# A change to a kernel

A Trainium2 kernel in raw Bass. Each change is traced through the code before it is run; then its result is given, and at the end why.

## The inputs

From the reference program:

~~~python
D_MODEL = 1024
BATCH = 1
SEQ = 256
DEPTH = 1
D_RNN = 1024
RNN_BLOCKS = 8
RNN_BLOCK_W = D_RNN // RNN_BLOCKS
CONV_W = 4
LRU_C = 8.0
N_HEADS = 8
HEAD_DIM = 128
D_ATTN = N_HEADS * HEAD_DIM
ROT_DIM = HEAD_DIM // 4
ROPE_THETA = 500000.0
DILATED_GROUPS = ((128, 1), (512, 4), (2048, 16))
NEG_INF = -1e30
IN_WIDTHS = (D_RNN, D_RNN, D_ATTN, D_ATTN, D_ATTN, D_ATTN, D_MODEL, D_MODEL)
D_IN = sum(IN_WIDTHS)
IN_SPLITS = [int(s) for s in np.cumsum(IN_WIDTHS)[:-1]]
NORM_EPS = 1e-6
DEPTH_2 = 2
PLE_DIM = 256
D_FF = 2816
EPS = 1e-6
ROPE_THETA_2 = 10000.0
RET_THETA = 10000.0
N_NORMS = 7
A_HEADS = 4
A_DK = 128
A_DV = 128
A_CHUNK = 64
B_Q_HEADS = 8
B_KV_HEADS = 2
B_HEAD_DIM = 64
B_WINDOW = 128
B_BLOCK = 128
C_HEADS = 4
C_DK = 256
C_DV = 512
C_CHUNK = 128
N_EVEN = (DEPTH_2 + 1) // 2
N_ODD = DEPTH_2 // 2
A_KW = A_HEADS * A_DK
A_VW = A_HEADS * A_DV
B_QW = B_Q_HEADS * B_HEAD_DIM
B_KW = B_KV_HEADS * B_HEAD_DIM
EVEN_IN = 2 * A_KW + 2 * A_VW + B_QW + 2 * B_KW
def setup_inputs(seed=0):
    out = dict(first_inputs(seed))
    for name, value in second_inputs(seed + 1).items():
        if name != "x":
            out[name + "_2"] = value
    return out
def setup_inputs(seed=0):
    import zlib
    import numpy as np
    out = dict(_drawn_inputs(seed))
    spreads = {}
    factors = {'g_norm': 8.0,
     'b_mod': 4.484,
     'b_gate': 27.388,
     'conv_b': 7.419,
     'b_a': 63.762,
     'b_x': 50.495,
     'hgrn_lb_2': 6.031}
    for name, (base, spread) in spreads.items():
        noise = np.random.default_rng([zlib.crc32(name.encode()), seed]).standard_normal(out[name].shape)
        drawn = base * np.exp(spread * noise) if base else spread * noise
        out[name] = __import__('jax').numpy.asarray(drawn.astype(out[name].dtype))
    for name, factor in factors.items():
        out[name] = (out[name] * factor).astype(out[name].dtype)
    return out
~~~

## The kernel

This version passes the check below. Parts that the changes do not touch are left out, as marked.

~~~python
import math
from contextlib import ExitStack
import numpy as np
import concourse.bass as bass
from concourse import mybir
from concourse.alu_op_type import AluOpType as ALU
F32 = mybir.dt.float32
F32R = mybir.dt.float32r
I32 = mybir.dt.int32
ACT = mybir.ActivationFunctionType
AX_X = mybir.AxisListType.X
P = 128
SEQ, D = 256, 1024
TOK = SEQ // P
KC = D // P
UNIT = 2048
RING = 4
BANK = 512
# ... lines 19 to 22 left out
CONV_W = 4
# ... lines 24 to 27 left out
FF_LOOPS = (FF_LAST - FF_FIRST) // 2 - 1
FF_CHUNKS = FF // P
PLE = 256
A_HEADS, A_CHUNK = 4, 64
B_HEADS, B_HD, B_KV = 8, 64, 2
C_HEADS, C_DK, C_DV = 4, 256, 512
FREQ1, FREQB, FREQC = ROT1 // 2, B_HD // 2, C_DK // 2
FREQS = FREQ1 + FREQB + FREQC
ROPE1 = slice(0, FREQ1)
ROPEB = slice(FREQ1, FREQ1 + FREQB)
ROPEC = slice(FREQ1 + FREQB, FREQS)
# ... lines 39 to 42 left out
U_EVEN_OUT, U_EVEN, U_ODD_IN, U_ODD_OUT = 4, 17, 24, 8
U_TOTAL = U_IN + U_OUT + 4 * (U_FFN_IN + U_FFN_OUT) + U_EVEN + U_ODD_IN + U_ODD_OUT + 2 * 4
# ... lines 45 to 63 left out
SWA_MIXES = (15, 17, 20, 22)
ODD_Q, ODD_K, ODD_G0, ODD_G1, ODD_V0, ODD_V1, ODD_O0, ODD_O1 = range(8)
RET_TURNS, RET_MIXES = (43, 48, 52, 57), (38, 43, 48, 52)
# ... lines 67 to 72 stand in the diff
    COL[_name] = _at
    _at += _n
N_COLS = _at
SETUP = N_COLS + 8 + FREQS + P
def build(nc, io):
    with ExitStack() as ctx:
        def sem(name):
            return ctx.enter_context(nc.semaphore(name))
        base = [(nc.sbuf_usable_end - nc.sbuf_bytes_remaining + 31) // 32 * 32]
        def placed(name, shape, dtype, at):
            return nc.alloc_sbuf_tensor_at(name, shape, dtype, offset=at)
        def sb(name, shape, dtype=F32):
            at = base[0]
            base[0] += (4 * int(np.prod(shape[1:])) + 31) // 32 * 32
            assert base[0] <= nc.sbuf_usable_end, (name, base[0], nc.sbuf_usable_end)
            return placed(name, shape, dtype, at)
# ... lines 89 to 91 left out
        mod_raw = placed("mod_raw", [P, N_MOD1, UNIT], F32, base[0] - 8 * RING * UNIT)
# ... lines 93 to 96 left out
        g_at = base[0]
        gpre = sb("gpre", [P, D])
        gpost = sb("gpost", [P, D])
        bgate = placed("bgate", [P, 2 * D], F32, g_at)
# ... lines 101 to 107 left out
        lb = sb("lb", [P, A_HEADS])
        om_lb = sb("om_lb", [P, A_HEADS])
        lb_m1 = sb("lb_m1", [P, A_HEADS])
        pos_f = sb("pos_f", [P, 4])
        mhalf = sb("mhalf", [P, A_HEADS])
        pre_ss = sb("pre_ss", [P, TOK])
        pre_ms = sb("pre_ms", [P, TOK])
        pre_rs = sb("pre_rs", [P, TOK])
# ... lines 116 to 129 left out
        setup_at = base[0]
        setup = placed("setup", [P, SETUP], F32, setup_at)
        cols, ident = setup[:, 0:N_COLS], setup[:, N_COLS + 8:SETUP - FREQS]
        pos_i, invf = setup[:, N_COLS:N_COLS + 8].bitcast(I32), setup[:, SETUP - FREQS:]
        base[0] += 4 * (SETUP - FREQS)
        const_at = base[0]
# ... lines 136 to 138 left out
        sink_b = sb("sink_b", [P, B_HEADS])
        onorm_a = sb("onorm_a", [P, P])
        nsink = sb("nsink", [P, B_HEADS])
# ... lines 142 to 147 stand in the diff
        qk_at = base[0]
        qT = sb("qT", [P, HEADS, SEQ])
        kT = sb("kT", [P, HEADS, SEQ])
        sgr = placed("sgr", [P, TOK, D], F32, qk_at)
        sga = placed("sga", [P, TOK, D], F32, qk_at + 4 * TOK * D)
        ang = placed("ang", [P, TOK, FREQS], F32, qk_at)
        trn = placed("trn", [P, TOK, FREQS], F32, qk_at + 4 * TOK * FREQS)
        red = placed("red", [P, TOK, FREQS], F32, qk_at + 8 * TOK * FREQS)
        mod_more = placed("mod_more", [P, 2, UNIT], F32, base[0] - 4 * TOK * D)
        v1 = sb("v1", [P, TOK, D])
        yat_at = base[0]
        yat = sb("yat", [P, TOK, D])
        mod_part = placed("mod_part", [P, 2 * D], F32, yat_at)
        sz_at = base[0]
        sz = sb("sz", [P, KC, SEQ])
        full = placed("full", [P, KC, SEQ], F32, sz_at)
# ... lines 164 to 166 left out
        ig_at = base[0]
        ig = sb("ig", [P, 4, SEQ])
        rope1_a = placed("rope1_a", [P, HEADS, 2, FREQ1], F32, yat_at)
        rope1_b = placed("rope1_b", [P, HEADS, 2, FREQ1], F32, yat_at + 8 * HEADS * FREQ1)
        gate_b = placed("gate_b", [P, D], F32, ig_at)
        w_ax_at = base[0]
        w_ax = sb("w_ax", [P, 2, 2, 4, P])
        s1_at = base[0]
        s1 = sb("s1", [P, 2, 3 * P])
        pos_row = placed("pos_row", [P, SEQ], I32, s1_at)
        gate_part = placed("gate_part", [P, D], F32, w_ax_at)
# ... lines 178 to 182 left out
        base[0] = pool_at
        pp1_at = nc.sbuf_usable_end // 128 * 128 - 4 * TOK * D
        pp = [sb("pp0", [P, TOK, D]),
              placed("pp1", [P, TOK, D], F32, pp1_at)]
# ... lines 187 to 192 left out
        assert base[0] <= pp1_at
        base[0] = pool_at
        base[0] = pool_at + 4 * TOK * D
        kk = sb("kk", [P, A_HEADS, SEQ])
        qsT = sb("qsT", [P, A_HEADS, SEQ])
        rope_at = base[0]
        eb = sb("eb", [P, A_HEADS, SEQ])
        ebd = sb("ebd", [P, A_HEADS, SEQ])
        ropeb_a = placed("ropeb_a", [P, B_HEADS + B_KV, 2, FREQB], F32, rope_at)
        ropeb_b = placed("ropeb_b", [P, B_HEADS + B_KV, 2, FREQB], F32, rope_at + 4 * D)
        ks_at = base[0]
        ks = sb("ks", [P, A_HEADS, SEQ])
        va = sb("va", [P, TOK, BANK])
        sga2 = sb("sga2", [P, TOK, A_HEADS, P])
        ymix_at = base[0]
        ymix = sb("ymix", [P, TOK, D])
        att_a = sb("att_a", [P, A_HEADS, 3 * P])
        kx_at = base[0]
        s2 = sb("s2", [P, 4, 3 * P])
        pt2 = sb("pt2", [P, 2, 3 * P])
        kx = placed("kx", [P, A_HEADS, SEQ], F32, kx_at)
        ky = placed("ky", [P, A_HEADS, P], F32, kx_at + 4 * A_HEADS * SEQ)
        kz = placed("kz", [P, A_HEADS, P], F32, kx_at + 4 * A_HEADS * (SEQ + P))
# ... lines 216 to 218 left out
        assert base[0] <= pp1_at, (base[0], pp1_at)
        fT = placed("fT", [P, A_HEADS, SEQ], F32, pp1_at)
        ff = placed("ff", [P, A_HEADS, SEQ], F32, pp1_at + 4 * A_HEADS * SEQ)
        pT = [placed("pT0", [P, 2, SEQ], F32, pp1_at), placed("pT1", [P, 2, SEQ], F32, ks_at)]
        pT_hi = [placed("pT0_hi", [P, 2, SEQ], F32R, pp1_at + 8 * SEQ), placed("pT1_hi", [P, 2, SEQ], F32R, ymix_at)]
        pT_lo = [placed("pT0_lo", [P, 2, SEQ], F32R, pp1_at + 16 * SEQ),
                 placed("pT1_lo", [P, 2, SEQ], F32R, ymix_at + 4 * D)]
        base[0] = pool_at
        qcT = sb("qcT", [P, KC, SEQ])
# ... lines 228 to 238 stand in the diff
        setup_loaded = sem("setup_loaded")
        x_loaded = [sem(f"x_loaded{t}") for t in range(TOK)]
        block1_loaded = sem("block1_loaded")
# ... lines 242 to 260 left out
        acc_free = [sem(f"acc_free{t}") for t in range(TOK)]
# ... lines 262 to 283 left out
        probs_ready, probs_turned, probs_moved = sem("probs_ready"), sem("probs_turned"), sem("probs_moved")
        mixed, mixed_read = sem("mixed"), sem("mixed_read")
        gate_zeroed, gate_bias = sem("gate_zeroed"), sem("gate_bias")
# ... lines 287 to 292 stand in the diff
        ea_ready, ebd_in, keys_ready = sem("ea_ready"), sem("ebd_in"), sem("keys_ready")
        sink_in, sink_exp = sem("sink_in"), sem("sink_exp")
        even_consts, swa_scored, swa_max, swa_p = sem("even_consts"), sem("swa_scored"), sem("swa_max"), sem("swa_p")
# ... lines 296 to 302 left out
        def lanes(t):
            return slice(P * t, P * t + P)
        def wait_rest(engine, u, it=None):
            engine.wait_ge(lo_ready, u + 1 if it is None else it * RING + (u + 1))
        def mod_source(half, r):
            pair, part = r // 2, slice(D * (r % 2), D * (r % 2) + D)
            if half == 0:
                return mod_raw[:, pair, part]
            return mod_raw[:, RING + 2 + pair, part] if pair < 2 else mod_more[:, pair - 2, part]
# ... lines 312 to 325 left out
        def _(act):
            n = {"u": 0, "e": [0, 0], "first": 0, "used": 0, "tb": 0, "ss": 0, "h": 0, "ple": 0, "mix": 0, "pre": 0,
                 "scaled": 0, "made": 0}
            def hi(times=1, it=None):
                for _ in range(times):
# ... lines 331 to 341 left out
                    act.activation(whi[:, u % RING, :], raw[:, u % RING, :], ACT.Copy).then_inc(hi_ready, 1)
            def sums(t, units=RING, it=None):
                n["e"][t] += 1
                if t == 0:
                    n["first"] += 1
                    act.wait_ge(first_sums, n["first"] if it is None else it + n["first"])
# ... lines 348 to 367 left out
            def feed(dst, t, parts=2):
                for i in range(parts):
                    b = next_turn()
                    act.activation(dst[:, 4 * i:4 * i + 4, lanes(t)],
                                   turn[:, b, :].rearrange("p (c s) -> p c s", c=4), ACT.Copy).then_inc(fed_hi, 1)
# ... lines 373 to 377 left out
            def first_rows():
                act.wait_ge(rstd_ready, 1)
                act.activation(xn[:, 0, :], h[:, 0, :], ACT.Copy, scale=rs[:, 0:1]).then_inc(x_staged[0], 1)
            def first_feed(half, t):
# ... lines 382 to 390 left out
                part = (slice(None), slice(4 * half, 4 * half + 4), lanes(t))
                act.activation(feed_hi[part], full[part], ACT.Copy).then_inc(fed_hi, 1)
# ... lines 393 to 406 left out
            def block1_sums(g, t):
                if g in (G_Q, G_K):
                    sums(t)
                    act.activation(xn[:, t, :], acc[t][:, :], ACT.Copy).then_inc(acc_free[t], 1)
                elif g == G_V:
                    sums(t)
                    act.activation(v1[:, t, :], acc[t][:, :], ACT.Copy).then_inc(acc_free[t], 1)
                elif g in (G_XZ0, G_XZ1):
                    sums(t)
                    act.activation(xn[:, t, 0:BANK], acc[t][:, 0:BANK], ACT.Copy).then_inc(staged_act, 1)
# ... lines 417 to 425 left out
                elif g == G_OA:
                    sums(t)
                    act.wait_ge(rnn_out, 2)
                    act.activation(feed_hi[:, :, lanes(t)], sz[:, :, lanes(t)], ACT.Copy).then_inc(rnn_fed_hi, 1)
# ... lines 430 to 435 left out
            def block1_turned(g, t):
                if g in (G_Q, G_K):
# ... lines 438 to 440 left out
                    act.activation(dst[:, 4:8, lanes(t)], turn[:, b, :].rearrange("p (c s) -> p c s", c=4),
                                   ACT.Copy).then_inc(moved[b], 1)
                elif g in (G_XZ0, G_XZ1):
# ... lines 444 to 446 left out
                    act.activation(xr[:, :, CONV_W - 1 + P * t:CONV_W - 1 + P * t + P],
                                   turn[:, b, :].rearrange("p (c s) -> p c s", c=4), ACT.Copy).then_inc(moved[b], 1)
                    n["tb"] += 1
                    if t == TOK - 1:
# ... lines 451 to 453 left out
                        for c in range(4):
                            f = 4 * half + c
                            act.activation(xc[:, c, :], xr[:, c, CONV_W - 1:], ACT.Identity,
                                           bias=cols[:, COL["conv_b"] + f:COL["conv_b"] + f + 1],
                                           scale=cols[:, COL["conv_w"] + 8 * (CONV_W - 1) + f:
# ... lines 459 to 461 left out
            def gates(half, which):
# ... lines 463 to 473 left out
                if which == 1:
# ... lines 475 to 478 left out
                    for c in range(4):
                        act.activation(xr[:, c, CONV_W - 1:], rg[:, c, :], ACT.Tanh,
                                       scale=sp8[:, 4 * half + c:4 * half + c + 1]).then_inc(tanh_done, 1)
            def decays(half):
                act.wait_ge(tanh_done, 4 * half + 4)
                for c in range(4):
                    act.activation(rg[:, c, :], rg[:, c, :], ACT.Exp,
                                   scale=nsp8[:, 4 * half + c:4 * half + c + 1]).then_inc(
# ... lines 487 to 498 left out
            for s in range(SLOTS + 1):
# ... lines 500 to 528 left out
                if s == PARAMETERS_SLOT:
                    act.wait_ge(lam_abs, 1)
                    act.activation(tiny[:, 2, :], tiny[:, 1, :], ACT.Exp, scale=-1.0).then_inc(lam_exp, 1)
                    act.wait_ge(lam_abs, 2)
                    act.activation(lb[:, :], tiny[:, 9, 0:A_HEADS], ACT.Sigmoid).then_inc(lb_ready, 1)
# ... lines 534 to 551 left out
            def embed(layer):
                act.wait_ge(ple_loaded, 16 * (layer + 1))
                act.activation(pT_hi[layer][:, :, :], pT[layer][:, :, :], ACT.Copy).then_inc(ple_hi, 1)
            def ffn(second, layer):
                def silu(t, it=None):
                    sums(t, it=it)
                    act.activation(sgl[:, t, :, :], acc[t][:, :].rearrange("p (i n) -> p i n", i=2)[:, :, 0:256],
                                   ACT.Silu, scale=pre_rs[:, t:t + 1]).then_inc(silu_done, 1)
                def hidden(t):
                    b = next_turn()
                    act.activation(hid_hi[:, 0:4, lanes(t)], turn[:, b, :].rearrange("p (c s) -> p c s", c=4),
                                   ACT.Copy).then_inc(fed_hi, 1)
# ... lines 564 to 567 left out
                def tile_rest(c, it=None):
                    n["e"][c] += 1
                    if c == 0:
                        n["first"] += 1
                        act.wait_ge(first_sums, n["first"] if it is None else it * 2 + n["first"])
# ... lines 573 to 576 left out
                    act.activation(sgl[:, c, :, :], both[:, :, 1, :], ACT.Copy).then_inc(rest_copied, 1)
                def tile_hi(j, it=None):
                    n["made"] += 1
                    act.wait_ge(hid_made, n["made"] if it is None else it * 2 + n["made"])
                    at = slice(2 * j, 2 * j + 2) if it is None else bass.ds(it * 4 + 2 * j, 2)
                    act.activation(hid_hi[:, at, :], hid[:, :, 0, :], ACT.Copy).then_inc(fed_hi, 1)
# ... lines 583 to 633 left out
                n.update(u=start["u"] + RING * FF_LOOPS, used=start["used"] + RING * FF_LOOPS,
                         first=start["first"] + 2 * FF_LOOPS, scaled=start["scaled"] + 2 * FF_LOOPS,
                         made=start["made"] + 2 * FF_LOOPS, e=[k + 2 * FF_LOOPS for k in start["e"]])
# ... lines 637 to 694 left out
            def mixer_end(units, junk):
                for t in range(TOK):
                    sums(t, units)
                    square_sum(acc[t][:, :], xn[:, t, :])
                    if t == 0:
                        hi()
                        feed(feed_hi, 0)
                    after_h()
                    pre_square(t, junk[t])
                    if t == 0:
                        hi(3)
            def even():
                act.wait_ge(even_loaded, 16 * 5)
                act.activation(bias_r[:, :], bias_b[:, :], ACT.Copy).then_inc(even_consts, 1)
                act.activation(ident_r[:, :], ident[:, :], ACT.Copy).then_inc(even_consts, 1)
# ... lines 710 to 720 left out
                def evacuate_swa(t):
                    pre_scale(t)
                    sums(t, units=3)
                    act.activation(vb[:, t, :], acc[t][:, BANK + P:BANK + 2 * P], ACT.Identity,
                                   scale=pre_rs[:, t:t + 1]).then_inc(v_ready, 1)
                    act.activation(xn[:, t, 0:BANK + P], acc[t][:, 0:BANK + P], ACT.Identity,
                                   scale=pre_rs[:, t:t + 1]).then_inc(acc_free[t], 1)
                def forget_query(t):
                    sums(t)
                    act.activation(xn[:, t, 0:BANK], acc[t][:, 0:BANK], ACT.Identity,
                                   scale=pre_rs[:, t:t + 1]).then_inc(staged_act, 1)
                    act.activation(xn[:, t, BANK:D], acc[t][:, BANK:D], ACT.Identity,
                                   scale=pre_rs[:, t:t + 1]).then_inc(acc_free[t], 1)
                def values(t):
# ... lines 735 to 737 left out
                    act.activation(sga2[:, t, :, :], acc[t][:, BANK:D].rearrange("p (a d) -> p a d", a=A_HEADS),
                                   ACT.Identity, scale=pre_rs[:, t:t + 1]).then_inc(acc_free[t], 1)
                def probs(k):
                    act.wait_ge(swa_max, k + 1)
                    for j in range(2):
                        i, s = k + 4 * j, 2 * (k % 2) + j
                        act.activation(s2[:, s, 0:P], aux[:, j, 0:P], ACT.Exp, bias=nm[:, i, 0:1],
                                       scale=B_HD ** -0.5, accum_out=den[:, i, 0:1])
                        last = act.activation(s2[:, s, P:], aux[:, j, P:3 * P], ACT.Exp, bias=nm[:, i, 1:2],
                                              scale=B_HD ** -0.5, accum_out=den[:, i, 1:2])
# ... lines 748 to 750 left out
                def probs_turned(k):
                    if k:
                        act.wait_ge(swa_mixed, 2 * k)
                    for j in range(2):
                        b = arrived(f"p{k + 4 * j}")
                        act.activation(pt2[:, j, :], turn[:, b, 0:3 * P], ACT.Copy).then_inc(pt_ready, 1)
                def fed(name, chunk, t):
                    b = arrived(name)
                    act.activation(feed_hi[:, chunk:chunk + 4, lanes(t)],
                                   turn[:, b, :].rearrange("p (c s) -> p c s", c=4), ACT.Copy).then_inc(fed_hi, 1)
# ... lines 761 to 793 left out
                for a in range(A_HEADS):
                    act.activation(ff[:, a, :], fT[:, a, :], ACT.Ln, scale=om_lb[:, a:a + 1],
# ... lines 796 to 800 left out
                act.activation(ks[:, :, :], fT[:, :, :], ACT.Exp, scale=-1.0).then_inc(ea_ready, 1)
# ... lines 802 to 811 left out
                act.activation(pp[1][:, 0, :], acc[0][:, :], ACT.Copy).then_inc(acc_free[0], 1)
# ... lines 813 to 818 left out
                act.activation(pp[1][:, 1, :], acc[1][:, :], ACT.Copy).then_inc(acc_free[1], 1)
# ... lines 820 to 834 left out
                sums(1, units=U_EVEN_OUT)
                square_sum(acc[1][:, :], xn[:, 1, :])
                hi()
# ... lines 838 to 843 stand in the diff
                def evacuate(g, t):
                    if g == ODD_Q:
                        pre_scale(t)
                    sums(t)
                    heads = acc[t][:, :].rearrange("p (a d) -> p a d", a=2)
                    if g in (ODD_Q, ODD_K):
                        act.activation(xn[:, t, :], acc[t][:, :], ACT.Identity, scale=pre_rs[:, t:t + 1])\
                            .then_inc(acc_free[t], 1)
                    elif g in (ODD_G0, ODD_G1):
                        first = 2 * (g - ODD_G0)
                        act.activation(sgc[:, t, first:first + 2, :], heads, ACT.Silu, scale=pre_rs[:, t:t + 1])\
                            .then_inc(acc_free[t], 1)
# ... lines 856 to 863 stand in the diff
                    act.activation(xn[:, t, 0:C_DV], aux[:, 0, :], ACT.Square, accum_out=ssm[:, k, 0:1])
                    act.activation(xn[:, t, C_DV:], aux[:, 1, :], ACT.Square, accum_out=ssm[:, k, 1:2])\
                        .then_inc(sqm_ready, 1)
                for s in range(8 * ODD_O1 + 2):
# ... lines 868 to 871 left out
                            evacuate(g - 1, 1)
                        feed(feed2_hi if k < TOK else feed_hi, k % TOK)
                    elif j == 0 and 1 <= g <= ODD_V1:
# ... lines 875 to 880 stand in the diff
                        evacuate(g, 0)
                    if s != 53 and g < ODD_O1 and j in (5, 6, 7) or j == 0 and g:
                        hi()
                    if s in ODD_TURNS:
                        n["tb"] += 1
                        b = next_turn()
# ... lines 887 to 893 stand in the diff
            embedding(0)
            ffn(False, 1)
            odd()
# ... lines 897 to 899 left out
        def _(sp):
# ... lines 901 to 939 left out
            for t in range(TOK):
                for half in range(2):
                    part = slice(BANK * half, BANK * half + BANK)
                    sp.wait_ge(normed, 2 * (TOK * (stages - 1) + t) + half + 1)
                    sp.dma_start(io["out"][lanes(t), part], h[:, t, part]).then_inc(stored, 16)
            sp.wait_ge(stored, 16 * 2 * TOK)
        @block.gpsimd
        def _(pool):
# ... lines 948 to 980 left out
            def rstd_heads(i, heads, width):
                n["ssm"] += 1
                pool.wait_ge(sqm_ready, n["ssm"])
                step(pool.tensor_scalar(msm[:, i, 0:heads], ssm[:, i, 0:heads], 1.0 / width, EPS,
                                        ALU.mult, ALU.add))
                pool.tensor_tensor(rsm[:, i, 0:heads], msm[:, i, 0:heads], mhalf[:, 0:heads], ALU.pow)\
# ... lines 987 to 994 left out
            for layer in range(2):
                norms()
                if layer == 0:
                    pool.wait_ge(even_loaded, 16 * 5)
                    for t in range(TOK):
                        pool.wait_ge(silu_ready, t + 1)
                        pool.tensor_tensor(sga2[:, t, :, :], sga2[:, t, :, :],
                                           onorm_a[:, :].rearrange("p (o d) -> p o d", o=1)
                                           .to_broadcast([P, A_HEADS, P]), ALU.mult).then_inc(gated, 1)
                    for t in range(TOK):
                        rstd_heads(t, A_HEADS, P)
                else:
                    pool.wait_ge(odd_loaded, 16 * 2)
                    for pair in range(2):
                        for t in range(TOK):
                            pool.wait_ge(acc_free[t], gates_at[TOK * pair + t])
                            part = sgc[:, t, 2 * pair:2 * pair + 2, :]
                            pool.tensor_tensor(part, part, onorm_c[:, :].rearrange("p (o d) -> p o d", o=1)
                                               .to_broadcast([P, 2, C_DV]), ALU.mult).then_inc(gated, 1)
                    for i in range(2 * TOK):
                        rstd_heads(i, 2, C_DV)
# ... lines 1016 to 1021 left out
                        rstd_pre(t)
        @block.vector
# ... lines 1024 to 1030 stand in the diff
            def settle():
                dve.wait_ge(dve_step, n["step"])
            def lo(times=1, it=None):
                for _ in range(times):
# ... lines 1035 to 1039 left out
                    dve.tensor_tensor(wlo[:, u % RING, :], raw[:, u % RING, :],
                                      whi[:, u % RING, :].bitcast(F32), ALU.subtract).then_inc(lo_ready, 1)
            def sums(t, units=RING, it=None):
                n["e"][t] += 1
                if t == 0:
                    n["first"] += 1
                    dve.wait_ge(first_sums, n["first"] if it is None else it + n["first"])
# ... lines 1047 to 1049 left out
            def no_sums(t, units=RING):
                n["e"][t] += 1
                n["first" if t == 0 else "used"] += 1 if t == 0 else units
# ... lines 1053 to 1063 left out
            def feed(dst, hi_part, t, parts=2):
                for i in range(parts):
# ... lines 1066 to 1068 left out
                    part = (slice(None), slice(4 * i, 4 * i + 4), lanes(t))
                    dve.tensor_tensor(dst[part], turn[:, b, :].rearrange("p (c s) -> p c s", c=4),
                                      hi_part[part].bitcast(F32), ALU.subtract).then_inc(moved[b], 1)
# ... lines 1072 to 1076 left out
            halves = [slice(0, BANK), slice(BANK, D)]
# ... lines 1078 to 1122 left out
            dve.tensor_tensor(tiny[:, 9, 0:A_HEADS], cols[:, COL["lb"]:COL["lb"] + A_HEADS],
                              cols[:, COL["lb"] + A_HEADS:COL["lb"] + 2 * A_HEADS], ALU.subtract).then_inc(lam_abs, 1)
# ... lines 1125 to 1155 left out
            def mod_ended(half):
# ... lines 1157 to 1161 left out
                part = slice(4 * half, 4 * half + 4)
# ... lines 1163 to 1165 left out
            def first_rest(half, t):
# ... lines 1167 to 1169 left out
                part = (slice(None), slice(4 * half, 4 * half + 4), lanes(t))
# ... lines 1171 to 1199 left out
            def reduced(table, shift):
                two_pi, parts = 2 * math.pi, []
                rest = two_pi
                for _ in range(3):
                    scale = 2.0 ** (7 - math.floor(math.log2(rest)))
# ... lines 1205 to 1271 left out
            def block1_sums(g, t):
# ... lines 1273 to 1284 left out
                elif g == G_OA:
# ... lines 1286 to 1289 left out
                    dve.tensor_tensor(feed_lo[:, :, lanes(t)], sz[:, :, lanes(t)],
                                      feed_hi[:, :, lanes(t)].bitcast(F32), ALU.subtract).then_inc(rnn_fed, 1)
# ... lines 1292 to 1360 left out
            def scan(half):
# ... lines 1362 to 1371 left out
                part = sz[:, 4 * half:4 * half + 4, :]
                dve.tensor_tensor(part, part, out[:, :, :], ALU.mult).then_inc(rnn_out, 1)
# ... lines 1374 to 1469 left out
            def ffn(second, layer):
# ... lines 1471 to 1478 left out
                def hidden(t):
# ... lines 1480 to 1482 left out
                    dve.tensor_tensor(hid_lo[:, 0:4, lanes(t)], turn[:, b, :].rearrange("p (c s) -> p c s", c=4),
                                      hid_hi[:, 0:4, lanes(t)].bitcast(F32), ALU.subtract).then_inc(moved[b], 1)
                def tile_sum(c, it=None):
# ... lines 1486 to 1488 left out
                    dve.wait_ge(rest_copied, n["rest"] if it is None else it * 4 + n["rest"])
# ... lines 1490 to 1496 left out
                def tile_product(it=None):
# ... lines 1498 to 1501 left out
                    dve.wait_ge(hid_made, n["made"] if it is None else it * 2 + n["made"])
# ... lines 1503 to 1536 left out
                n.update(u=start["u"] + RING * FF_LOOPS, used=start["used"] + RING * FF_LOOPS,
                         first=start["first"] + 2 * FF_LOOPS, fed=start["fed"] + 2 * FF_LOOPS,
                         silu=start["silu"] + 2 * FF_LOOPS, e=[k + 2 * FF_LOOPS for k in start["e"]],
                         made=start["made"] + 2 * FF_LOOPS, rest=start["rest"] + 4 * FF_LOOPS)
# ... lines 1541 to 1623 left out
            def mixer_end(units):
                for t in range(TOK):
                    sums(t, units)
                    scale_out(t, acc[t][:, :], xn[:, t, :])
                    add_out(t, xn[:, t, :], True)
                    if t == 0:
                        feed(feed_lo, feed_hi, 0)
                    lo(RING - 1 if t == 0 else 1)
            def even():
# ... lines 1633 to 1648 left out
                def fed(name, chunk, t):
# ... lines 1650 to 1652 left out
                    part = (slice(None), slice(chunk, chunk + 4), lanes(t))
                    dve.tensor_tensor(feed_lo[part], turn[:, b, :].rearrange("p (c s) -> p c s", c=4),
                                      feed_hi[part].bitcast(F32), ALU.subtract).then_inc(moved[b], 1)
# ... lines 1656 to 1735 left out
                dve.tensor_tensor(by_chunk(ebd),
                                  by_chunk(fT)[:, :, A_CHUNK - 1:A_CHUNK].to_broadcast([P, n_ch, A_CHUNK]),
                                  by_chunk(fT), ALU.subtract).then_inc(ebd_in, 1)
# ... lines 1739 to 1749 left out
                mark(dve.tensor_tensor(chunk_of(ky, 0), chunk_of(kx, 0),
                                       last_of(1).to_broadcast([P, A_HEADS, A_CHUNK]), ALU.mult))
                settle()
                dve.tensor_tensor(kz[:, :, :], ky[:, :, :], last_of(2).to_broadcast([P, A_HEADS, P]), ALU.mult)\
# ... lines 1754 to 1757 left out
                def attend(heads):
                    for a in heads:
                        n["aux"] += 1
                        dve.wait_ge(aux_ready, n["aux"])
                        dve.copy_predicated(att_a[:, a, :], mask_a[:, :].bitcast(I32), aux[:, a % 2, 0:3 * P])\
                            .then_inc(aux_read, 1)
                no_sums(1)
                no_sums(0)
# ... lines 1766 to 1770 left out
                no_sums(1, 1)
                lo()
                for t in range(TOK):
                    dve.wait_ge(sq_ready, t + 1)
                    dve.reduce_sum(ssm[:, t, 0:A_HEADS], xn[:, t, 0:BANK].rearrange("p (a d) -> p a d", a=A_HEADS), AX_X)\
                        .then_inc(sqm_ready, 1)
                dve.wait_ge(gated, TOK)
                for t in range(TOK):
                    dve.wait_ge(rstdm_ready, t + 1)
                    for a in range(A_HEADS):
                        ins = dve.scalar_tensor_tensor(ymix[:, t, P * a:P * a + P], aux[:, t, P * a:P * a + P],
                                                       rsm[:, t, a:a + 1], sga2[:, t, a, :], ALU.mult, ALU.mult)
                        if a < A_HEADS - 1:
                            mark(ins)
                        if a == A_HEADS - 2:
# ... lines 1786 to 1801 left out
            def odd():
                feed(feed_lo, feed_hi, 1)
                def attend(a):
                    n["aux"] += 1
# ... lines 1806 to 1811 stand in the diff
                    rotate(t, C_HEADS, FREQC, ROPEC, ropec_a, ropec_b, C_DK)
                def gate_out(k):
                    pair, t = k // TOK, k % TOK
# ... lines 1815 to 1823 left out
                for s in range(8 * ODD_O1 + 2):
                    g, j = s // 8, s % 8
                    if s in ODD_TURNS and j == 4:
                        take((qcT if s < 15 else kcT)[:, 0:4, lanes(ODD_TURNS[s])])
# ... lines 1828 to 1835 stand in the diff
                    if s in RET_OUT:
                        gate_out(RET_OUT.index(s))
                    if s in ODD_HEADS:
# ... lines 1839 to 1850 stand in the diff
                mixer_end(U_ODD_OUT)
            ffn(False, 0)
            even()
# ... lines 1854 to 1860 left out
        def _(pe):
# ... lines 1862 to 1866 left out
            def three(out, xh, xl, wh, wl, first, last):
                pe.matmul(out, xh, wh, start=first, stop=False)
                pe.matmul(out, xh, wl, start=False, stop=False)
                return pe.matmul(out, xl, wh, start=False, stop=last)
            def rounded(out, xh, xl, wh, first):
                pe.matmul(out, xh, wh, start=first, stop=False)
                pe.matmul(out, xl, wh, start=False, stop=False)
            def wide(u, i, t, it=None):
                s, out = u % RING, acc[t][:, BANK * (i // 2):BANK * (i // 2) + BANK]
                for k in range(4):
                    c, w = 4 * (i % 2) + k, slice(BANK * k, BANK * k + BANK)
                    rounded(out, feed_hi[:, c, lanes(t)], feed_lo[:, c, lanes(t)], whi[:, s, w], c == 0)
                rest(u, t, it)
                for k in range(4):
                    c, w = 4 * (i % 2) + k, slice(BANK * k, BANK * k + BANK)
                    last = pe.matmul(out, feed_hi[:, c, lanes(t)], wlo[:, s, w], start=False, stop=c == KC - 1)
                return last
            def narrow(u, t):
# ... lines 1885 to 1887 left out
                rest(u, t)
# ... lines 1889 to 1892 left out
            def deep(u, i, t, xh, xl, chunk, first, last):
                s = u % RING
                for k in range(2):
                    for half in range(2):
                        w = slice(D * k + BANK * half, D * k + BANK * half + BANK)
                        rounded(acc[t][:, BANK * half:BANK * half + BANK], xh[:, chunk + k, lanes(t)],
                                xl[:, chunk + k, lanes(t)], whi[:, s, w], first and k == 0)
                rest(u, t)
                for k in range(2):
                    for half in range(2):
                        w = slice(D * k + BANK * half, D * k + BANK * half + BANK)
# ... lines 1904 to 1909 left out
            def rest(u, t, it=None):
# ... lines 1911 to 2208 left out
            def even():
# ... lines 2210 to 2262 left out
                def hgrn_scores(heads):
# ... lines 2264 to 2266 left out
                    for a in heads:
                        n["aux"] += 1
                        if a >= 2:
                            pe.wait_ge(aux_read, n["aux"] - 2)
# ... lines 2271 to 2275 left out
                def hgrn_mix():
                    pe.wait_ge(aux_read, n["aux"])
# ... lines 2278 to 2310 left out
                for s, (kind, k, i, t) in enumerate(slots):
# ... lines 2312 to 2353 left out
                    if kind == "ple0":
                        rest(u, t)
                    if kind == "swa" and i == 2:
                        ins = narrow(u, t)
                    elif kind in ("swa", "fq", "ig"):
                        ins = wide(u, i, t)
                    elif kind == "ple1":
                        ins = deep(u, 0, t, pT_hi[1], pT_lo[1], 0, True, True)
                    elif kind == "ple0":
# ... lines 2363 to 2371 left out
            def odd():
                def scores(heads):
                    for a in heads:
                        n["aux"] += 1
                        pe.wait_ge(aux_read, n["aux"] - 2)
# ... lines 2377 to 2380 left out
                            last = pe.matmul(aux[:, a % 2, SEQ:3 * P], kcT[:, 2 * a + c, P:], qcT[:, 2 * a + c, P:],
                                             start=(c == 0), stop=(c == 1))
                        last.then_inc(aux_ready, 1)
# ... lines 2384 to 2399 stand in the diff
                    pe.wait_ge(ret_taken, k + 1)
                    uses[k] = n["tb"], n["tb"] + 1
                    feed_rows(sgc[:, t, 2 * pair:2 * pair + 2, :].rearrange("p a d -> p (a d)"))
# ... lines 2403 to 2408 left out
                for s in range(8 * (ODD_O1 + 1)):
# ... lines 2410 to 2432 left out
                    if g <= ODD_V1:
# ... lines 2434 to 2478 left out
def kernel(**inputs):
# ... lines 2480 to 2487 left out
    first = [x_r[:, half[0]], z_r[:, half[0]], q, k, v, z_a]
# ... lines 2489 to 2545 left out
~~~

## The check

Each version is built for the chip and then run in the instruction-level simulator with its race detector on. The run must end, and the outputs must be finite and agree with the reference within bounds. A version can fail by a data race, a semaphore race, a deadlock, NaN or inf, wrong values, a read of memory that it has not written, or a refusal by the build. The simulator fills memory that was never written with NaN and refuses most reads of bytes that still belong to an earlier tile.

## Change 1, to the kernel above

~~~diff
--- before.py
+++ after.py
@@ -67,6 +67,7 @@
 RET_SQUARES, RET_OUT = (39, 44, 48, 53), (41, 46, 50, 55)
 ODD_TURNS = {7: 0, 12: 1, 15: 0, 20: 1}
 ODD_HEADS = {23: (0, 1), 25: (2, 3)}
+ATT_SPLITS = {25: (0, 1), 28: (2, 3)}
 COL, _at = {}, 0
 for _name, _n in (("c", 8), ("g_norm", 8), ("b_mod", 16), ("conv_w", 32), ("conv_b", 8), ("b_a", 8),
                   ("b_x", 8), ("lam", 8), ("lb", 8)):
@@ -142,6 +143,7 @@
         ident_r = sb("ident_r", [P, P], F32R)
         bias_r = sb("bias_r", [P, 3 * P], F32R)
         decay = placed("decay", [P, C_HEADS, 3 * P], F32, const_at)
+        att_lo = placed("att_lo", [P, C_HEADS, 3 * P], F32R, const_at)
         onorm_c = placed("onorm_c", [P, C_DV], F32, const_at + 4 * C_HEADS * 3 * P)
         pool_at = (const_at + 4 * (C_HEADS * 3 * P + C_DV) + 127) // 256 * 256 + P
         base[0] = pool_at
@@ -228,11 +230,16 @@
         kcT = sb("kcT", [P, KC, SEQ])
         feed2_hi = placed("feed2_hi", [P, KC, SEQ], F32R, pool_at)
         feed2_lo = placed("feed2_lo", [P, KC, SEQ], F32R, pool_at + 4 * KC * SEQ)
-        vc = sb("vc", [P, TOK, C_HEADS, C_DV])
+        junk_c = placed("junk_c", [P, TOK, D], F32, base[0])
+        vc_hi = sb("vc_hi", [P, TOK, C_HEADS, C_DV], F32R)
         sgc = sb("sgc", [P, TOK, C_HEADS, C_DV])
-        att_c = sb("att_c", [P, C_HEADS, 3 * P])
+        att_hi = sb("att_hi", [P, C_HEADS, 3 * P], F32R)
+        ropec_at = base[0]
         ropec_a = sb("ropec_a", [P, C_HEADS, 2, FREQC])
         ropec_b = sb("ropec_b", [P, C_HEADS, 2, FREQC])
+        att_c = placed("att_c", [P, C_HEADS, 3 * P], F32, ropec_at)
+        vc_lo = placed("vc_lo", [P, TOK, 2, C_DV], F32R, ropec_at)
+        assert base[0] <= pp1_at
         acc = [ctx.enter_context(nc.psum_tensor(f"acc{t}", [P, 2 * BANK], F32)) for t in range(TOK)]
         turn = ctx.enter_context(nc.psum_tensor("turn", [P, 2, BANK], F32))
         aux = ctx.enter_context(nc.psum_tensor("aux", [P, 2, BANK], F32))
@@ -287,6 +294,7 @@
         gateb_ready, gateb_moved = sem("gateb_ready"), sem("gateb_moved")
         silu_done = sem("silu_done")
         v_ready = sem("v_ready")
+        att_rounded, att_split, vc_rounded = sem("att_rounded"), sem("att_split"), sem("vc_rounded")
         ret_mixed, ret_taken = sem("ret_mixed"), sem("ret_taken")
         aux_ready, aux_read = sem("aux_ready"), sem("aux_read")
         f_sig, logs_ready, b_ready = sem("f_sig"), sem("logs_ready"), sem("b_ready")
@@ -838,6 +846,7 @@
                 after_h()
                 pre_square(1, ymix[:, 1, :])
             def odd():
+                heads0 = A_HEADS
                 feed(feed_hi, 1)
                 load_gains(gpost, io["norm_g"][1, 3:4, :], post_loaded)
                 load_gains(gpre, io["norm_g"][1, 4:5, :], pre_loaded)
@@ -856,8 +865,11 @@
                         gates_at.append(n["e"][t])
                     else:
                         first = 2 * (g - ODD_V0)
-                        act.activation(vc[:, t, first:first + 2, :], heads, ACT.Identity, scale=pre_rs[:, t:t + 1])\
-                            .then_inc(acc_free[t], 1)
+                        act.activation(vc_hi[:, t, first:first + 2, :], heads, ACT.Identity, scale=pre_rs[:, t:t + 1])\
+                            .then_inc(vc_rounded, 1)
+                def attention_hi(a):
+                    act.wait_ge(aux_read, heads0 + a + 1)
+                    act.activation(att_hi[:, a, :], att_c[:, a, :], ACT.Copy).then_inc(att_rounded, 1)
                 def squares(k):
                     act.wait_ge(ret_mixed, k + 1)
                     t = k % TOK
@@ -875,6 +887,9 @@
                         evacuate(g - 1, 1)
                     if s == 53:
                         hi()
+                    if s in ATT_SPLITS:
+                        for a in ATT_SPLITS[s]:
+                            attention_hi(a)
                     if s in RET_SQUARES:
                         squares(RET_SQUARES.index(s))
                     if j == 4 and g <= ODD_V1:
@@ -887,7 +902,7 @@
                         act.activation((qcT if s < 15 else kcT)[:, 4:8, lanes(ODD_TURNS[s])],
                                        turn[:, b, :].rearrange("p (c s) -> p c s", c=4), ACT.Copy)\
                             .then_inc(moved[b], 1)
-                mixer_end(U_ODD_OUT, [vc[:, t, 0:2, :].rearrange("p a d -> p (a d)") for t in range(TOK)])
+                mixer_end(U_ODD_OUT, [junk_c[:, t, :] for t in range(TOK)])
             ffn(False, 0)
             even()
             ffn(True, 0)
@@ -1024,7 +1039,7 @@
         def _(dve):
             n = {"u": 0, "e": [0, 0], "first": 0, "used": 0, "tb": 0, "fed": 0, "rs": 0, "step": 0, "silu": 0,
                  "h": 0, "ple": 0, "post": 0, "pre": 0, "aux": 0, "att": 0,
-                 "made": 0, "rest": 0}
+                 "made": 0, "rest": 0, "v": 0}
             def mark(ins):
                 n["step"] += 1
                 ins.then_inc(dve_step, 1)
@@ -1806,6 +1821,21 @@
                     dve.wait_ge(aux_ready, n["aux"])
                     dve.tensor_tensor(att_c[:, a, :], aux[:, a % 2, 0:3 * P], decay[:, a, :], ALU.mult)\
                         .then_inc(aux_read, 1)
+                def attention_lo(a):
+                    dve.wait_ge(att_rounded, a + 1)
+                    dve.tensor_tensor(att_lo[:, a, :], att_c[:, a, :], att_hi[:, a, :].bitcast(F32), ALU.subtract)\
+                        .then_inc(att_split, 1)
+                def values_lo(g, t):
+                    no_sums(t)
+                    n["v"] += 1
+                    first = 2 * (g - ODD_V0)
+                    if g > ODD_V0:
+                        dve.wait_ge(ret_mixed, TOK)
+                    dve.wait_ge(vc_rounded, n["v"])
+                    dve.scalar_tensor_tensor(vc_lo[:, t, :, :],
+                                             acc[t][:, :].rearrange("p (a d) -> p a d", a=2), pre_rs[:, t:t + 1],
+                                             vc_hi[:, t, first:first + 2, :].bitcast(F32), ALU.mult, ALU.subtract)\
+                        .then_inc(acc_free[t], 1)
                 def turned_in(t):
                     no_sums(t)
                     dve.wait_ge(acc_free[t], n["e"][t])
@@ -1828,8 +1858,10 @@
                         n["tb"] += 1
                     if j == 4 and g <= ODD_K:
                         turned_in(0)
+                    elif j == 4 and g < ODD_V0:
+                        no_sums(0)
                     elif j == 4 and g <= ODD_V1:
-                        no_sums(0)
+                        values_lo(g, 0)
                     if s in RET_TURNS:
                         k = RET_TURNS.index(s)
                         feed(*((feed2_lo, feed2_hi) if k < TOK else (feed_lo, feed_hi)), k % TOK)
@@ -1839,12 +1871,17 @@
                         dve.wait_ge(odd_loaded, 16 * 2)
                         for a in ODD_HEADS[s]:
                             attend(a)
+                    if s - 2 in ATT_SPLITS:
+                        for a in ATT_SPLITS[s - 2]:
+                            attention_lo(a)
                     if g < ODD_O1 and j in (6, 7) or j == 0 and g:
                         lo(1 if j else 2)
                     if j == 0 and g in (ODD_Q + 1, ODD_K + 1):
                         turned_in(1)
-                    elif j == 0 and 1 <= g <= ODD_V1 + 1:
+                    elif j == 0 and 1 <= g <= ODD_V0:
                         no_sums(1)
+                    elif j == 0 and ODD_V0 < g <= ODD_V1 + 1:
+                        values_lo(g - 1, 1)
                     if s in ODD_TURNS and j != 4:
                         take((qcT if s < 15 else kcT)[:, 0:4, lanes(ODD_TURNS[s])])
                         n["tb"] += 1
@@ -2384,16 +2421,16 @@
                 def mix(k):
                     pair, t = k // TOK, k % TOK
                     if k == 0:
-                        pe.wait_ge(aux_read, n["aux"])
+                        pe.wait_ge(att_split, C_HEADS)
                     else:
                         pe.wait_ge(ret_taken, k)
                     pe.wait_ge(acc_free[t], evacuated[t] + ODD_V0 + pair + 1)
                     for e in range(2):
                         a = 2 * pair + e
-                        last = pe.matmul(aux[:, e, :], att_c[:, a, P * t:P * t + P], vc[:, 0, a, :],
-                                         start=True, stop=(t == 0))
-                        if t == 1:
-                            last = pe.matmul(aux[:, e, :], att_c[:, a, 2 * P:], vc[:, 1, a, :], start=False, stop=True)
+                        for c in range(t + 1):
+                            part = slice(P * (t + c), P * (t + c) + P)
+                            last = three(aux[:, e, :], att_hi[:, a, part], att_lo[:, a, part],
+                                         vc_hi[:, c, a, :], vc_lo[:, c, e, :], c == 0, c == t)
                     last.then_inc(ret_mixed, 1)
                 def turned_out(k):
                     pair, t = k // TOK, k % TOK
~~~

### Trace

1. The diff in order.
- Constant: `ATT_SPLITS` gives slots 25 and 28.
- SBUF: `att_lo` (F32R, [P,4,384]) at `const_at`, over `decay`.
- SBUF: `vc` becomes `vc_hi`; `junk_c` takes its first 8192 bytes; `att_hi` takes the old place of `att_c`; `att_c` and `vc_lo` lie over `ropec_a`/`ropec_b`; one new assert.
- Semaphores: `att_rounded`, `att_split`, `vc_rounded`.
- ACT: `heads0`; value evacuation increments `vc_rounded`, not `acc_free[t]`; `attention_hi`; a new junk operand.
- DVE: `n["v"]`, `attention_lo`, `values_lo`, and a changed split of `no_sums`.
- PE: `mix` waits for `att_split` and issues `three` per chunk.

2. Space. The old odd region is 8192 (`qcT`) + 8192 + 16384 + 16384 + 6144 + 4096 + 4096 = 63488 bytes. The new one sums the same terms, with `vc_hi` and `att_hi` in place. `att_c` needs 6144 and `vc_lo` 2·2·512·4 = 8192 of the 8192 bytes from `ropec_at`, so neither runs past the end. Can the new `assert base[0] <= pp1_at` fire? The even region's printed `sb` calls, with the 8192 bytes from `pool_at` that come before them, sum to 60416 with its own assert, and lines 216 to 218 are left out, so the limit cannot be formed exactly. In `even`, `pp[1]` is filled from `acc`; the printed `deep(u, 0, t, pT_hi[1], pT_lo[1], ...)` suggests that it holds the layer 1 product, which must outlive `odd`. If so, an odd region reaching past `pp1_at` would have spoiled it in the passing kernel. The build total is unchanged; only the assert carries a small doubt.

3. Overlay of `att_c` on the rope scratch. `turned_in` runs `rotate` at DVE slots 4, 8, 12 and 16. `attend` first writes `att_c` at slot 23, after DVE's wait on `turned` at slot 20, whose turns PE issued behind `staged_dve`. The last rope use precedes it.

4. Overlay of `att_lo` on `decay`. `attend(a)` reads `decay[:, a, :]` at slot 23 (a=0,1) and 25 (a=2,3), with `then_inc(aux_read, 1)`. `attention_lo(a)` writes the same 1536 bytes at slot 27 or 30, after `att_rounded >= a+1`. That increment follows ACT's `aux_read >= heads0 + a + 1`. Is `heads0` = 4 right? PE's `hgrn_scores` guards with `if a >= 2` and waits `n["aux"] - 2`, which fits a start at 0, and the even DVE `attend` increments once per head. Thus `aux_read` is 4 on entry and 5..8 follow heads 0..3. Head a's `decay` has been read before it is overwritten, and no later head reads those bytes. `onorm_c` starts after them.

5. Same-engine read after write. `attention_lo` reads the `att_c` that DVE itself wrote. The Trainium skill's Vector page warns that the pipeline drain alone does not make this safe. Here the chain DVE `aux_read` → ACT → `att_rounded` → DVE wait supplies a semaphore. `att_hi` comes from ACT through the same wait.

6. Waits around slots 23 to 30. ACT at 25 needs DVE 23; DVE 27 needs ACT 25; ACT 28 needs DVE 25; DVE 30 needs ACT 28. Could the ACT wait at 25 starve PE of weights? ACT's `hi()` runs at j = 5, 6, 7 and the next j = 0, so at slot 24 all four units of g=3 are rounded and PE can reach slot 31. The slots of the PE `scores` calls are left out, but DVE already waited on them at 23 and 25. Slot 30's split precedes that slot's `lo`, and its partner at ACT 28 needs nothing later. No cycle appears.

7. `vc_lo` over `att_c`. `vc_lo[:, 0]` covers bytes 0..4095, heads 0, 1 and part of 2; `vc_lo[:, 1]` covers the rest. First write is `values_lo(4, 0)` at slot 36. ACT's reads ended before `att_rounded` = 4, which DVE awaited at slot 30; DVE's own reads come before slot 30's `lo`, whose `lo_ready` PE awaits before the sums that ACT evacuates ahead of `vc_rounded`, which DVE awaits at slot 36. PE never reads `att_c` now. The bytes are free.

8. `values_lo` counts. ACT calls evacuate V0/V1 at slots 36, 40, 44 and 48, each one `vc_rounded`. DVE: j==4 with g=4,5 gives 36 and 44; j==0 with g=5,6 gives `values_lo(4,1)` at 40 and `(5,1)` at 48. `n["v"]` runs 1, 2, 3, 4 in the same order. `no_sums(0)` still happens for g = 2, 3 and, inside, 4, 5; `no_sums(1)` at g = 3, 4 and, inside, 5, 6. The totals match the old code.

9. PSUM use. ACT reads `acc[t]` first; DVE reads it only after `vc_rounded`; `acc_free[t]` comes after both. The page on PSUM forbids two engines on one bank and quadrant together; that cannot happen here. The instruction has one PSUM tensor input, one SBUF tensor and a [P,1] scalar, with a four-byte SBUF output: legal. `pre_rs` is ordered for DVE through ACT's `pre_scale` and `vc_rounded`.

10. In `odd`'s group evacuations `acc_free` now has two incrementing engines. Can the pool's wait at `gates_at` be met by the wrong one? The gate count is reached by ACT's own G0/G1 increment; DVE's value increment follows ACT's later evacuation, so the order is fixed.

11. Reuse of `vc_lo` for the second pair. V1 writes wait `ret_mixed >= 2`, with `mix` at PE slots 38, 43, 48, 52. `mix(1)` needs `ret_taken >= 1` from `gate_out(0)` at DVE slot 41, which needs ACT `squares(0)` at 39. It also needs `acc_free[1]` for V0, from DVE slot 40. All precede DVE slot 44, where `values_lo(5, 0)` waits, so no cycle. `mix(2)` needs DVE 44 and `gate_out(1)` at 46; `mix(3)` needs DVE 48 and `gate_out(2)` at 50. At DVE 48 the `feed` for k=1 comes before `values_lo(5, 1)`; PE's need for `acc_free[1]` at the sixth count arises at slot 52. The slot of `turned_out(1)` is left out, but nothing printed ties it to that later count.

12. Operands of `mix`. t=0: c=0, part 0:128. t=1: c=0 part 128:256, c=1 part 256:384. These equal the old slices. `three` sets start only for c==0's first product and stop only on c==t's last. Each `e` has its own bank. `vc_lo[:, c, e, :]` holds head 2·pair+e. For `mix(1)`, chunk 0's rest was covered by `mix(0)`'s wait on `acc_free[0]`; for `mix(3)` by `mix(2)`'s. The second product restores the rounding of the values and the third that of the attention, so precision stays near fp32.

13. The removed wait `aux_read, n["aux"]` protected `aux`. `att_split >= 4` follows `attention_lo(3)`, itself after `aux_read` = 8. It covers the same reads, plus `att_hi` through `att_rounded`.

14. `junk_c` lies over `vc_hi[:, 0]`. The junk writes come in `mixer_end` after `sums` of the output products, the last of which PE issues behind `mix(3)`; DVE's reads ended before `acc_free`. Nothing reads the squares back. ACT's first writes of `att_hi` likewise come after the `aux_read` chain of this layer.

15. Weighing. No fault was found. The riskiest new access is the second write of `vc_lo` while PE may still read the first pair; `dve.wait_ge(ret_mixed, TOK)` closes it, and the slot order shows no cycle from that wait. Residual doubt lies in the assert and the left-out PE lines. The forecast is that the version passes.

Verdict before the run: it passes the check (chance of passing: 88 in 100).

### Result

The version passed the check. It also gave the right result on a Trainium2 chip.

## Why change 1 passed

A near version read memory that it had not written, or went out of bounds:

~~~text
RuntimeError: Attempt to read data for sbuf tensor pp1_130 (id: 87) accessed memory that's potentially conflicting with
  - vc_lo_175 (line 84, 
~~~

From that version to this one:

~~~diff
--- before.py
+++ after.py
@@ -239,6 +239,6 @@
         ropec_b = sb("ropec_b", [P, C_HEADS, 2, FREQC])
         att_c = placed("att_c", [P, C_HEADS, 3 * P], F32, ropec_at)
-        vc_lo = placed("vc_lo", [P, TOK, C_HEADS, C_DV], F32R, ropec_at)
-        assert ropec_at + 4 * TOK * C_HEADS * C_DV <= nc.sbuf_usable_end
+        vc_lo = placed("vc_lo", [P, TOK, 2, C_DV], F32R, ropec_at)
+        assert base[0] <= pp1_at
         acc = [ctx.enter_context(nc.psum_tensor(f"acc{t}", [P, 2 * BANK], F32)) for t in range(TOK)]
         turn = ctx.enter_context(nc.psum_tensor("turn", [P, 2, BANK], F32))
@@ -1830,6 +1830,8 @@
                     n["v"] += 1
                     first = 2 * (g - ODD_V0)
+                    if g > ODD_V0:
+                        dve.wait_ge(ret_mixed, TOK)
                     dve.wait_ge(vc_rounded, n["v"])
-                    dve.scalar_tensor_tensor(vc_lo[:, t, first:first + 2, :],
+                    dve.scalar_tensor_tensor(vc_lo[:, t, :, :],
                                              acc[t][:, :].rearrange("p (a d) -> p a d", a=2), pre_rs[:, t:t + 1],
                                              vc_hi[:, t, first:first + 2, :].bitcast(F32), ALU.mult, ALU.subtract)\
@@ -2429,5 +2431,5 @@
                             part = slice(P * (t + c), P * (t + c) + P)
                             last = three(aux[:, e, :], att_hi[:, a, part], att_lo[:, a, part],
-                                         vc_hi[:, c, a, :], vc_lo[:, c, a, :], c == 0, c == t)
+                                         vc_hi[:, c, a, :], vc_lo[:, c, e, :], c == 0, c == t)
                     last.then_inc(ret_mixed, 1)
                 def turned_out(k):
~~~

The easiest break is placement. `vc_lo` starts at `ropec_at`, where `ropec_a` and `ropec_b` reserve 4096 + 4096 = 8192 bytes. With shape `[P, TOK, 2, C_DV]` it takes 2·2·512·4 = 8192 bytes and ends at `base[0]`, and `assert base[0] <= pp1_at` keeps it below `pp1`.

The near version held all four heads: 2·4·512·4 = 16384 bytes, so 8192 past `base[0]`. Its assert compared only with `nc.sbuf_usable_end`, and `pp1` lies just below that end. `even` fills `pp[1]` from `acc`; the message shows a read of `pp1` whose bytes conflicted with `vc_lo`. The deciding rule, from the message, is that the simulator refuses most reads of bytes since written by another tensor.

Halving the buffer makes both pairs share it. `dve.wait_ge(ret_mixed, TOK)` holds the second pair's writes until `mix(0)` and `mix(1)` have read the first, and `vc_lo[:, c, e, :]` selects the head within the pair. `mix(2)` and `mix(3)` wait for `acc_free`, which `values_lo` now increments after the new rest is written. The effect of dropping that `ret_mixed` wait was not run.

The trace in hindsight. Steps 2, 7 and 11 decided it: `vc_lo` needs 8192 of the 8192 bytes from `ropec_at`; `att_c` is finished before slot 36; the writes at 44 and 48 wait for `ret_mixed` to reach 2. Recounted, the odd region is 63488 bytes, the printed even sums with the 8192 bytes before them are 60416, and the four `vc_rounded` increments fall at 36, 40, 44 and 48. Step 2 also supposed that `pp1` holds the layer 1 product, which an overrun would spoil; the near version's message confirms the conflict with `pp1`, not what it held. The build settles the open assert. Step 2's total and its use of `pp1`, the slots of `scores` and `turned_out(1)` in steps 6 and 11, and step 4's start at 0 rested partly on left-out lines; the run met no fault there.

To carry over. When a buffer is placed by hand over scratch, add its bytes from its start and compare the end with the next live buffer, not just the end of memory. If it is halved to fit, find the wait that holds the second fill until the first has been read.
